# A change to a kernel

A Trainium2 kernel in raw Bass. Each change is traced through the code before it is run; then its result is given, and at the end why.

## The inputs

From the reference program:

~~~python
D_MODEL = 1024
BATCH = 1
SEQ = 512
DEPTH = 1
POOL_WINDOWS = (2, 4, 8, 16)
POOL_WIDTH = D_MODEL // 2
POOL_GROUP = POOL_WIDTH // len(POOL_WINDOWS)
HEAD_DIM = 64
N_HEADS = (D_MODEL // 2) // HEAD_DIM
N_KV_HEADS = 2
ATTN_WIDTH = N_HEADS * HEAD_DIM
KV_WIDTH = N_KV_HEADS * HEAD_DIM
WINDOW = 128
BLOCK = 128
ROPE_THETA = 500000.0
ROT_DIM = HEAD_DIM // 4
MIX_WIDTH = POOL_WIDTH + ATTN_WIDTH
IN_WIDTH = POOL_WIDTH + ATTN_WIDTH + 2 * KV_WIDTH
D_FF = 2816
EPS = 1e-6
NEG_INF = -1e30
NSA_HEADS = 8
NSA_KV_GROUPS = 2
NSA_GROUP = NSA_HEADS // NSA_KV_GROUPS
NSA_WIDTH = NSA_HEADS * HEAD_DIM
NSA_KV_WIDTH = NSA_KV_GROUPS * HEAD_DIM
CMP_BLOCK = 32
CMP_STRIDE = 16
CMP_SPAN = CMP_BLOCK // CMP_STRIDE
CMP_HIDDEN = 256
SLC_BLOCK = 64
SLC_RATIO = SLC_BLOCK // CMP_STRIDE
SLC_TOPK = 16
OVERLAP_W = (1, 2, 2, 2, 1)
WINDOW_2 = 512
WIN_QBLOCK = 128
REL_BUCKETS = 32
REL_MAX_DIST = 128
RWKV_HEADS = 8
RWKV_WIDTH = RWKV_HEADS * HEAD_DIM
LORA_W = 64
LORA_A = 64
def setup_inputs(seed=0):
    out = dict(first_inputs(seed))
    for name, value in second_inputs(seed + 1).items():
        if name != "x":
            out[name + "_2"] = value
    return out
def setup_inputs(seed=0):
    import zlib
    import numpy as np
    out = dict(_drawn_inputs(seed))
    spreads = {}
    factors = {'sinks': 6.346,
     'ffn2_post': 3.291,
     'q_norm_g_2': 8.0,
     'k_norm_g_2': 8.0,
     'cmp_pe_k_2': 8.0,
     'cmp_pe_v_2': 5.617,
     'rwkv_w2_2': 7.624,
     'rwkv_a0_2': 7.147,
     'rwkv_k_k_2': 24.587,
     'rwkv_k_a_2': 4.198,
     'rwkv_ln_g_2': 3.003,
     'rwkv_ln_b_2': 52.203,
     'conv_b_2': 8.0,
     'rel_bias_2': 7.447}
    for name, (base, spread) in spreads.items():
        noise = np.random.default_rng([zlib.crc32(name.encode()), seed]).standard_normal(out[name].shape)
        drawn = base * np.exp(spread * noise) if base else spread * noise
        out[name] = jnp.asarray(drawn.astype(out[name].dtype))
    for name, factor in factors.items():
        out[name] = (out[name] * factor).astype(out[name].dtype)
    return out
~~~

## The kernel

This version passes the check below. Parts that the changes do not touch are left out, as marked.

~~~python
import math
from contextlib import ExitStack
import concourse.bass as bass
from concourse import mybir
F32 = mybir.dt.float32
F32R = mybir.dt.float32r
I32 = mybir.dt.int32
ACT = mybir.ActivationFunctionType
ALU = mybir.AluOpType
AX_X = mybir.AxisListType.X
P = 128
S = 512
D = 1024
KD = D // P
NT = S // P
FF = 2816
KF = FF // P
EPS = 1e-6
NH = 8
HD = 64
# ... lines 21 to 30 left out
STREAM = (("ffn1_up", 2 * KF), ("ffn1_down", 3 * KD), ("w_in", 10), ("w_out", KD), ("ffn2_up", 2 * KF),
          ("ffn2_down", 3 * KD), ("nsa", 11), ("rwkv", 14), ("gates", 2 * KD), ("merge", KD), ("w_out_2", KD),
          ("conv_up", 2 * KF), ("conv_down", 3 * KD), ("end", 0))
FIRST = {}
_n = 0
for _stage, _count in STREAM:
    FIRST[_stage] = _n
    _n += _count
PARAMS = (("ffn1_pre", KD), ("ffn1_post", KD), ("mix_pre", KD), ("mix_post", KD), ("ffn2_pre", KD),
          ("ffn2_post", KD), ("attn_norm", KD), ("ffn_norm", KD), ("pool_scale", 4), ("g_pool", 4),
          ("g_attn", 4), ("sinks", 8), ("eps", 1), ("half_pi", 1), ("inv_freq", 1), ("rot_sign", 1), ("q_norm", 1),
          ("k_norm", 1), ("sees_block", 1), ("mu", 14), ("w0", 4), ("a0", 4), ("k_k", 4), ("k_a", 4), ("r_k", 4),
          ("ln_g", 4), ("ln_b", 4), ("gn_eps", 1), ("ln_256", 1), ("conv_b", 2 * KF), ("conv_w0", 2 * KF),
          ("conv_w1", 2 * KF), ("conv_w2", 2 * KF))
# ... lines 45 to 52 left out
PREPARE_AT = {4: 1, 5: 2, 6: 4, 8: 6}
NFILL, LATE = 14 + 2 * KD, 7
NUNIT = 2 * NT
NORMS = (("ffn1", KD), ("mix", KD), ("pool", 4), ("attn", 4), ("ffn2", KD), ("nsa", KD), ("conv", KD))
# ... lines 57 to 65 stand in the diff
    "pair_read": UPS + (("conv", KF),), "silu": UPS + (("conv", KF),), "a32": UPS + (("conv", 2 * KF),),
    "a_ready": UPS + (("conv", KF),), "sq": OUTS, "acc": OUTS, "y_read": OUTS, "scaled": OUTS,
    "acc_zero": tuple((tag, 1) for tag, _ in OUTS),
    "scores": (("swa", 2 * NUNIT), ("nsa", 10 * NUNIT)), "masked": (("swa", 4 * NUNIT), ("nsa", 10 * NUNIT)),
# ... lines 70 to 80 left out
def build(nc, x, positions, params, const, mix_const, w_pool, w_ffn1_gu, w_ffn1_down, w_in, w_out, w_ffn2_gu,
          w_ffn2_down, w_nsa, nsa_const, rel_bias, distance_code, cmp_pe, cmp_w1, cmp_w2,
          w_rwkv, rwkv_const, rwkv_w2a2, rwkv_g2, w_gates, w_merge, w_out_2, w_conv_up, w_conv_down, out):
    with ExitStack() as ctx:
        def sb(name, shape, dt=F32):
            return ctx.enter_context(nc.sbuf_tensor(name, shape, dt))
        sems = {}
        def sem(name):
            name = SHARED.get(name, (name, 0))[0]
            if name not in sems:
                sems[name] = ctx.enter_context(nc.semaphore(name))
            return sems[name]
        def nth(name, count):
            return sem(name), count + SHARED.get(name, (name, 0))[1]
        with ExitStack() as scope:
            xT = scope.enter_context(nc.sbuf_tensor("xT", [P, KD, S], F32))
# ... lines 97 to 105 left out
        ident, ones = cst[:, 0, :], cst[:, 1, :]
# ... lines 107 to 110 left out
        sq = sb("sq", [P, 2, S])
        acc = sb("acc", [P, S])
        rstd = sb("rstd", [P, S])
        tmp = sb("tmp", [P, 2, S])
# ... lines 115 to 120 left out
        bank = [ctx.enter_context(nc.psum_tensor(f"bank{i}", [P, S], F32)) for i in range(8)]
        with ExitStack() as scope:
            h_hi = scope.enter_context(nc.sbuf_tensor("h_hi", [P, KD, S], F32R))
            h_lo = scope.enter_context(nc.sbuf_tensor("h_lo", [P, KD, S], F32R))
# ... lines 125 to 140 left out
        with ExitStack() as scope:
            def in_a(name, shape, dt=F32):
                return scope.enter_context(nc.sbuf_tensor(name, shape, dt))
            z = in_a("z", [P, 10, S])
            mixed = in_a("mixed", [P, KD, S])
# ... lines 146 to 163 left out
        with ExitStack() as scope:
            with ExitStack() as early:
                def in_e(name, shape, dt=F32):
                    return early.enter_context(nc.sbuf_tensor(name, shape, dt))
# ... lines 168 to 202 left out
        def param(name, k=0):
            return prm[:, COL[name] + k:COL[name] + k + 1]
# ... lines 205 to 229 left out
        def _(sp):
# ... lines 231 to 233 left out
            sp.dma_start(prm[:, :], params).then_inc(sem("params_in"), 16)
# ... lines 235 to 258 left out
            sp.wait_ge(*nth("w_used", FIRST["w_in"]))
# ... lines 260 to 266 left out
            sp.wait_ge(*nth("w_used", FIRST["nsa"]))
# ... lines 268 to 278 left out
            sp.dma_start(x_dram.ap(), xT[:, :, :].rearrange("p a b -> p (a b)")).then_inc(sem("x_out"), 16)
# ... lines 280 to 303 left out
            sp.dma_start(xT[:, :, :].rearrange("p a b -> p (a b)"), x_dram.ap()).then_inc(sem("x_back"), 16)
# ... lines 305 to 314 left out
        def _(pool):
            def split(c, turn, s, width=CHUNK, first=False):
                pool.wait_ge(*nth(f"w_in{s}", (turn + 1) * 16))
                if not first:
                    pool.wait_ge(*nth("w_used", c - RING + 1))
# ... lines 320 to 322 left out
                nc.gpsimd.tensor_tensor(w_lo[:, s, 0:width], raw, w_hi[:, s, 0:width].bitcast(F32),
                                        ALU.subtract).then_inc(sem("w_split"), 1)
# ... lines 325 to 343 left out
            stream(FIRST["ffn1_up"], 2 * KF, first=True)
# ... lines 345 to 347 left out
            stream(FIRST["ffn2_up"], 2 * KF)
# ... lines 349 to 364 left out
            for m in range(4):
# ... lines 366 to 368 left out
                nc.gpsimd.tensor_tensor(o_lo[:, m, :], oA2[:, m, :], o_hi[:, m, :].bitcast(F32), ALU.subtract)\
                    .then_inc(sem("o_ready"), 1)
            for m in range(4):
                pool.wait_ge(*nth("gn_out", m + 1))
                nc.gpsimd.tensor_tensor(o_lo[:, 4 + m, :], yl[:, m, :], o_hi[:, 4 + m, :].bitcast(F32), ALU.subtract)\
                    .then_inc(sem("o_ready"), 1)
            stream(FIRST["merge"] + RING, KD - RING)
            stream(FIRST["w_out_2"], KD)
            stream(FIRST["conv_up"], 2 * KF)
# ... lines 378 to 384 stand in the diff
                    if each:
                        pe.wait_ge(*nth(each, k + 1))
                    hi = w_hi[:, s, (k - w0) * P:(k - w0 + 1) * P]
                    lo = w_lo[:, s, (k - w0) * P:(k - w0 + 1) * P]
# ... lines 389 to 404 stand in the diff
                    body(i, False)
            def ffn_down(tag, c0, read):
                pe.wait_ge(*nth(tag + "_a_ready", KF))
                def body(i, first):
                    for u in range(4):
                        if not first:
                            pe.wait_ge(*nth(read, 4 * i + u - 3))
                        for j, (a, b) in enumerate(DOWN_SPLIT):
                            v = 3 * u + j
                            last = chunk(12 * i + (c0 + v), (c0 + v) % RING, a, b, a_hi, a_lo, bank[4 + u][:, :],
                                         j == 0, j == 2)
                            last.then_inc(sem("w_used"), 1)
                body(0, True)
# ... lines 418 to 426 stand in the diff
                        pe.wait_ge(*nth(read, wait))
                    chunk(c, (c0 + u) % RING, 0, KD, hi, lo, bank[4 + u % 4][:, :], True, True,
                          tag + "_h_ready" if first else None).then_inc(sem("w_used"), 1)
                for u in range(4):
                    tile(c0 + u, u, u == 0 and h_ready)
                with pe.Fori(1, n // 4) as i:
# ... lines 433 to 469 left out
            pe.wait_ge(*nth("const_in", 16))
            for n in range(NT):
                pe.wait_ge(*nth(f"x_in{n}", 16))
                for k in range(KD):
# ... lines 474 to 481 stand in the diff
            nc.tensor.matmul(bank[0][:, :], ones, acc[:, :], start=True, stop=True).then_inc(sem("ffn1_post_sum"), 1)
            sum_squares("mix", KD, "mix_in_sq", "mix_in_sq_used")
            def mix_in(j):
                if j >= 4:
                    pe.wait_ge(*nth("z_read", j - 3 if j < 6 else j))
                c = FIRST["w_in"] + j
                chunk(c, c % RING, 0, KD, h_hi, h_lo, bank[4 + j % 4 if j < 6 else 7][:, :], True, True,
                      "mix_h_ready" if j == 0 else None).then_inc(sem("w_used"), 1)
# ... lines 490 to 532 left out
            sum_squares("pool", 4, "pool_in_sq", "pool_in_sq_used", 7)
            pe.wait_ge(*nth("swa_masked", 4 * len(units)))
            sum_squares("attn", 4, "attn_in_sq", "attn_in_sq_used")
            pe.wait_ge(*nth("swa_out_read", len(units)))
            pe.wait_ge(*nth("pool_in_rstd", 1))
            for k in (0, 4):
                for u in range(4):
                    c = FIRST["w_out"] + u
                    last = chunk(c, c % RING, k, k + 4, h_hi, h_lo, bank[4 + u][:, :], k == 0, k == 4,
                                 "wout_h_ready" if u == 0 else None, w0=0)
                    if k:
                        last.then_inc(sem("w_used"), 1)
            for u in range(4, KD):
                c = FIRST["w_out"] + u
                pe.wait_ge(*nth("wout_y_read", u - 3))
# ... lines 548 to 554 stand in the diff
            nc.tensor.matmul(bank[0][:, :], ones, acc[:, :], start=True, stop=True).then_inc(sem("ffn2_post_sum"), 1)
            sum_squares("nsa", KD, "nsa_in_sq", "nsa_in_sq_used")
            project("nsa", FIRST["nsa"], 11, "zn_read")
            pe.wait_ge(*nth("nsa_small_in", 8 * 16))
# ... lines 559 to 565 left out
            def fill(n=1):
                for f in range(filled[0], filled[0] + n):
                    if f == NFILL - 1:
                        pe.wait_ge(*nth("fill_read", NFILL - LATE + 1))
                    elif 4 <= f <= NFILL - LATE:
                        pe.wait_ge(*nth("fill_read", f - 3 if f < 14 else f))
                    chunk(FIRST["rwkv"] + f, (FIRST["rwkv"] + f) % RING, 0, KD, h_hi, h_lo,
                          bank[fill_bank(f)][:, :], True, True).then_inc(sem("w_used"), 1)
# ... lines 574 to 659 left out
            def nsa_weigh(n, g, unit):
                c0 = 2 * P * (unit % 2)
                dst = bank[6][:, c0:c0 + 2 * P]
# ... lines 663 to 875 left out
            def project_a(m):
                c = FIRST["merge"] + m
                chunk(c, c % RING, 0, 4, o_hi, o_lo, bank[2 * (m % 4)][:, :], True, True)
            def project_b(m):
                c = FIRST["merge"] + m
                chunk(c, c % RING, 4, 8, o_hi, o_lo, bank[2 * (m % 4) + 1][:, :], True, True,
                      "o_ready" if m == 0 else None, w0=0).then_inc(sem("w_used"), 1)
# ... lines 883 to 890 left out
            for m in range(2, KD):
                if m >= 4:
                    pe.wait_ge(*nth("m_ready", m - 3))
                project_a(m)
# ... lines 895 to 901 stand in the diff
            for n in range(NT):
                for h in range(2):
                    for k in range(4):
                        last = nc.tensor.transpose(bank[2 * n + h][:, k * P:(k + 1) * P],
                                                   xT[:, 4 * h + k, n * P:(n + 1) * P], ident)
                    last.then_inc(sem("out_turned"), 1)
        @block.scalar
        def _(act):
            def logs():
                nc.scalar.preload_act_table_set("natural_log_exp_and_others")
            def round_h(tag, k0, n):
                for k in range(n):
                    act.wait_ge(*nth(tag + "_h32", k + 1))
                    nc.scalar.activation(h_hi[:, k0 + k, :], tmp[:, k % 2, :], ACT.Copy).then_inc(sem(tag + "_h_hi"), 1)
            def inv_rms(tag, ready, count, n=D, b=0):
                act.wait_ge(*nth(ready, count))
                nc.scalar.activation(rstd[:, :], bank[b][:, :], ACT.Ln, bias=param("eps"), scale=1.0 / n)\
                    .then_inc(sem(tag + "_ln"), 1)
                act.wait_ge(*nth(tag + "_ln", 1))
                nc.scalar.activation(rstd[:, :], rstd[:, :], ACT.Exp, scale=-0.5).then_inc(sem(tag + "_rstd"), 1)
            def pre_norm_sums(tag, x_ready, count, src, k0, n, b):
                for k in range(n):
                    act.wait_ge(*nth(x_ready, k + 1 if count is None else count))
                    if k >= 2:
                        act.wait_ge(*nth(tag + "_in_sq_used", k - 1))
                    nc.scalar.activation(sq[:, k % 2, :], src[:, k0 + k, :], ACT.Square)\
                        .then_inc(sem(tag + "_in_sq"), 1)
                inv_rms(tag + "_in", tag + "_in_sq_used", n, n * P, b)
# ... lines 930 to 946 stand in the diff
                    act.wait_ge(*nth("w_used", c0 + per * (m + 1)))
                    if m >= 2:
                        act.wait_ge(*nth(tag + "_acc", m - 1))
                    nc.scalar.activation(sq[:, m % 2, :], bank[4 + m % 4][:, :], ACT.Square).then_inc(sem(tag + "_sq"), 1)
# ... lines 951 to 957 stand in the diff
            pre_norm("mix", "ffn1_x_ready")
            nc.scalar.preload_act_table(ACT.Sin)
            act.wait_ge(*nth("angle_step", 10))
            nc.scalar.activation(sin_t[:, :], ang[:, 0, :], ACT.Sin).then_inc(sem("sine"), 1)
            nc.scalar.activation(cos_t[:, :], ang[:, 2, :], ACT.Sin, bias=param("half_pi"), scale=-1.0)\
                .then_inc(sem("sine"), 1)
            logs()
            def copy_in(m):
                act.wait_ge(*nth("w_used", FIRST["w_in"] + m + 1))
                nc.scalar.activation(z[:, m, :], bank[4 + m % 4 if m < 6 else 7][:, :], ACT.Copy)\
# ... lines 968 to 971 left out
            nc.scalar.activation(v_tok[:, :, :].rearrange("p n c -> p (n c)"), bank[6][:, :], ACT.Copy)\
                .then_inc(sem("v_read"), 1)
            units = [(n, g) for n in range(NT) for g in range(2)]
            def exps(n, g, unit):
                width = (2 if n else 1) * P
                act.wait_ge(*nth("swa_masked", 4 * (unit + 1)))
                for h in range(4):
                    s = sc[:, unit % 2, h, 0:width]
                    nc.scalar.activation(s, s, ACT.Exp, bias=small[:, unit % 2, 0, h:h + 1], scale=-1.0,
# ... lines 981 to 984 left out
            def copies(n, g, unit):
# ... lines 986 to 988 left out
                for b in range(2 if n else 1):
                    last = nc.scalar.activation(pT[:, b, :, :].rearrange("p h t -> p (h t)"), bank[4 + b][:, :],
                                                ACT.Copy)
                last.then_inc(sem("swa_turned_read"), 1)
            def store_out(n, g, unit):
                act.wait_ge(*nth("swa_out", unit + 1))
                nc.scalar.activation(mixed[:, 4 + 2 * g:6 + 2 * g, n * P:(n + 1) * P],
                                     bank[6][:, 0:2 * P].rearrange("p (i t) -> p i t", i=2), ACT.Copy)\
# ... lines 997 to 1005 left out
                store_out(n, g, u)
            pre_norm_sums("pool", "pooled", 4, mixed, 0, 4, 7)
            round_h("pool", 0, 4)
# ... lines 1009 to 1015 stand in the diff
            pre_norm("nsa", "ffn2_x_ready")
            for m in range(11):
                act.wait_ge(*nth("w_used", FIRST["nsa"] + m + 1))
                nc.scalar.activation(zn[:, m, :], bank[4 + m % 4][:, :], ACT.Copy).then_inc(sem("zn_read"), 1)
# ... lines 1020 to 1022 left out
            logs()
            filled = [0]
            def fill_out(n=1):
                for f in range(filled[0], filled[0] + n):
                    act.wait_ge(*nth("w_used", FIRST["rwkv"] + f + 1))
# ... lines 1028 to 1030 left out
                    elif f >= 8 and f % 4 == 0 and late < 0:
                        act.wait_ge(*nth(f"fill_out{f // 4 % 2}", 64 * (f // 8)))
                    place = stage[:, f % 8, :] if late < 0 else late_stage[:, late, :]
                    nc.scalar.activation(place, bank[fill_bank(f)][:, :], ACT.Copy).then_inc(sem("fill_read"), 1)
# ... lines 1035 to 1038 left out
            def head_rms(i, width=S):
# ... lines 1040 to 1042 left out
                nc.scalar.activation(tmp[:, i % 2, 0:width], bank[i % 2][:, 0:width], ACT.Ln, bias=param("eps"),
                                     scale=1.0 / HD).then_inc(sem("head_ln"), 1)
                act.wait_ge(*nth("head_ln", i + 1))
                nc.scalar.activation(tmp[:, i % 2, 0:width], tmp[:, i % 2, 0:width], ACT.Exp, scale=-0.5)\
                    .then_inc(sem("head_rstd"), 1)
            for i in range(6):
                nc.scalar.activation(sq[:, i % 2, :], zn[:, i if i < 2 else i + 4, :], ACT.Square)\
# ... lines 1050 to 1058 left out
            for v in range(2):
# ... lines 1060 to 1062 left out
                if v == 0:
# ... lines 1064 to 1067 left out
                    nc.scalar.activation(sq[:, 0, 0:2 * NCMP], kcn[:, :], ACT.Square).then_inc(sem("head_sq"), 1)
# ... lines 1069 to 1076 left out
            def nsa_exps(n, g, unit):
                for i in range(10):
# ... lines 1079 to 1083 left out
                    else:
                        for k in range(2):
                            c = 2 * k + i - 8
                            s = Ec[:, unit % 2, c, 0:8 * n + 7]
                            nc.scalar.activation(s, s, ACT.Exp, bias=stat[:, unit % 2, 0, c:c + 1], scale=-1.0,
# ... lines 1089 to 1091 left out
            def nsa_copies(n, g, unit):
                items = 2 * (n + 1) + 1
                c0 = 2 * P * (unit % 2)
                for x in range(items):
# ... lines 1096 to 1100 left out
                    nc.scalar.activation(p2T[0:rows, k % 2, :, :].rearrange("p h t -> p (h t)"),
                                         bank[4 + k % 2][0:rows, :], ACT.Copy).then_inc(sem("p2T_ready"), 1)
                turn[0] += items
                act.wait_ge(*nth("p2T_used", turn[0]))
                nc.scalar.activation(oA[:, 2 * g:2 * g + 2, n * P:(n + 1) * P],
                                     bank[6][:, c0:c0 + 2 * P].rearrange("p (i t) -> p i t", i=2), ACT.Copy)\
# ... lines 1107 to 1118 left out
                nsa_copies(n, g, u)
            def rw_prepare(m, step):
                if step == 1:
                    act.wait_ge(*nth("lora", m + 1))
# ... lines 1123 to 1129 stand in the diff
                        act.wait_ge(*nth("rw_head_sum", 2 * m))
                    nc.scalar.activation(sq[:, 0, :], pair_sets[m % 2][0][:, :], ACT.Square).then_inc(sem("rw_square"), 1)
                elif step == 3:
                    act.wait_ge(*nth("cumulative", m + 1))
                    nc.scalar.activation(UPTO[:, :], CUM[:, :], ACT.Exp, scale=-KAPPA).then_inc(sem("decays"), 1)
                    nc.scalar.activation(PREV[:, :], PREV[:, :], ACT.Exp, scale=-KAPPA).then_inc(sem("decays"), 1)
                    act.wait_ge(*nth("decays", 3 * m + 2))
                    nc.scalar.activation(INV[:, :], CUM[:, :], ACT.Exp, scale=KAPPA).then_inc(sem("decays"), 1)
                elif step == 5:
                    act.wait_ge(*nth("kk_sum", m + 1))
                    nc.scalar.activation(tmp[:, 0, :], tmp[:, 0, :], ACT.Ln, scale=65536.0).then_inc(sem("kk_ln"), 1)
                    act.wait_ge(*nth("kk_ln", m + 1))
                    nc.scalar.activation(tmp[:, 0, :], tmp[:, 0, :], ACT.Exp, bias=param("ln_256"), scale=-0.5)\
# ... lines 1143 to 1150 left out
            def rw_turned(m, part):
                for i in range(2 * part, 2 * part + 2):
                    act.wait_ge(*nth("rw_turned", 4 * m + i + 1))
                    nc.scalar.activation(flat(pair_sets[m % 2][3 + i][:, :, :]), bank[3 + 4 * (i % 2)][:, :],
                                         ACT.Copy).then_inc(sem("rw_tok"), 1)
            rw_turned(0, 0)
            rw_turned(0, 1)
            for m in range(4):
                if m < 3:
                    rw_prepare(m + 1, 1)
                for k in range(1, 6):
                    for half in range(2):
                        act.wait_ge(*nth("level_x", 10 * m + 2 * (k - 1) + half + 1))
                        nc.scalar.activation(flat(X[:, half, :, :]), bank[0 if half else 4][:, :], ACT.Copy)\
# ... lines 1165 to 1167 left out
                for half in range(2):
                    act.wait_ge(*nth("akv", 2 * m + half + 1))
                    nc.scalar.activation(flat(AkV[:, half, :, :]), bank[0 if half else 4][:, 0:4 * HD], ACT.Copy)\
                        .then_inc(sem("akv_read"), 1)
                for half in range(2):
                    act.wait_ge(*nth("ug", 2 * m + half + 1))
                    nc.scalar.activation(flat(UG[:, half, :, :]), bank[1 if half else 5][:, :], ACT.Copy)\
# ... lines 1175 to 1183 left out
            logs()
            for m in range(4):
                act.wait_ge(*nth("gn_centred", m + 1))
                nc.scalar.activation(gn_work[m], yl[:, m, :], ACT.Square).then_inc(sem("gn_sq"), 1)
            for m in range(4):
                act.wait_ge(*nth("gn_var", m + 1))
                nc.scalar.activation(gn_work[m], bank[m][:, :], ACT.Ln, bias=param("gn_eps"), scale=1.0 / HD)\
                    .then_inc(sem("gn_ln"), 1)
# ... lines 1192 to 1198 stand in the diff
                nc.scalar.activation(sq[:, 0, :], tmp[:, 1, :], ACT.Silu).then_inc(sem("conv_silu"), 1)
        @block.vector
        def _(dve):
            def pre_norm(tag, gain, ready, src=xT, k0=0, n=KD, done=0):
                dve.wait_ge(*nth(tag + "_in_rstd", 1))
                def rest(k):
                    dve.wait_ge(*nth(tag + "_h_hi", k + 1))
                    nc.vector.tensor_tensor(h_lo[:, k0 + k, :], tmp[:, k % 2, :], h_hi[:, k0 + k, :].bitcast(F32),
                                            ALU.subtract).then_inc(sem(ready), 1)
                for k in range(n):
                    if k >= 2 or done:
                        dve.wait_ge(*nth(ready, done + k - 1))
                    nc.vector.scalar_tensor_tensor(tmp[:, k % 2, :], src[:, k0 + k, :], param(gain, k), rstd[:, :],
                                                   ALU.mult, ALU.mult).then_inc(sem(tag + "_h32"), 1)
# ... lines 1213 to 1223 stand in the diff
                            .then_inc(sem(tag + "_a32"), 1)
                        nc.vector.tensor_tensor(sq[:, u, :], tmp[:, u, :], bank[2 * u + 1][:, :], ALU.mult)\
                            .then_inc(sem(tag + "_pair_read"), 1)
                        dve.wait_ge(*nth(tag + "_a32", p + 1))
                        dve.wait_ge(*nth(tag + "_pair_read", p + 1))
                        nc.vector.tensor_tensor(lo, sq[:, u, :], hi.bitcast(F32), ALU.subtract)\
                            .then_inc(sem(tag + "_a_ready"), 1)
                with dve.Fori(0, KF // 2) as i:
                    body(i, False)
            def sum_out(tag):
                nc.vector.memset(acc[:, :], 0.0).then_inc(sem(tag + "_acc_zero"), 1)
                dve.wait_ge(*nth(tag + "_acc_zero", 1))
                for m in range(KD):
                    dve.wait_ge(*nth(tag + "_sq", m + 1))
# ... lines 1238 to 1244 stand in the diff
                    nc.vector.scalar_tensor_tensor(tmp[:, k % 2, :], y[:, k, :], param(gain, k), rstd[:, :],
                                                   ALU.mult, ALU.mult).then_inc(sem(tag + "_scaled"), 1)
# ... lines 1247 to 1260 stand in the diff
            pre_norm("mix", "mix_pre", "mix_h_ready")
            TURN = (6.28125, 0.0019350051879882812, 3.0199159819e-7)
            step = [0]
            def link(ins):
# ... lines 1265 to 1270 left out
            link(nc.vector.tensor_scalar(a0, a0, param("inv_freq"), None, ALU.mult))
            link(nc.vector.tensor_scalar(a1, a0, 1.0 / (2.0 * math.pi), ROUND, ALU.mult, ALU.add))
            link(nc.vector.tensor_scalar(a1, a1, -ROUND, None, ALU.add))
            for part in TURN:
                link(nc.vector.scalar_tensor_tensor(a0, a1, -part, a0, ALU.mult, ALU.add))
# ... lines 1276 to 1279 left out
            nc.vector.tensor_scalar(sin_t[:, :], sin_t[:, :], param("rot_sign"), None, ALU.mult)\
                .then_inc(sem("sine_step"), 1)
            dve.wait_ge(*nth("sine_step", 1))
            for i in range(6):
                dve.wait_ge(*nth("rot_done", i + 1))
                if i < 2:
                    b, r, to, factor = bank[2 * i][:, :], bank[2 * i + 1][:, :], k_rot[:, i, :], 1.0
                else:
                    b, to, factor = z[:, i, :], q_rot[:, i - 2, :], -0.125
# ... lines 1289 to 1291 left out
                nc.vector.scalar_tensor_tensor(tmp[:, 0, :], b, factor, cos_t[:, :], ALU.mult, ALU.mult)\
                    .then_inc(sem("rot_step"), 1)
                nc.vector.scalar_tensor_tensor(tmp[:, 1, :], r, factor, sin_t[:, :], ALU.mult, ALU.mult)\
                    .then_inc(sem("rot_step"), 1)
                dve.wait_ge(*nth("rot_step", 2 * i + 2))
                nc.vector.tensor_tensor(to, tmp[:, 0, :], tmp[:, 1, :], ALU.add).then_inc(sem("rot_used"), 1)
# ... lines 1298 to 1305 left out
            def pool_difference(g):
# ... lines 1307 to 1321 left out
                nc.vector.scalar_tensor_tensor(dif[:, PAD:], win[:, src, 2 * PAD:], 1.0 / (2 << g), u[:, PAD:],
                                               ALU.mult, ALU.subtract).then_inc(sem("pool_diff"), 1)
                dve.wait_ge(*nth("pool_diff", g + 1))
            def pooled(g):
                dve.wait_ge(*nth("pool_product", g + 1))
                nc.vector.tensor_scalar(mixed[:, g, :], bank[7][:, :], param("pool_scale", g), None, ALU.mult)\
                    .then_inc(sem("pooled"), 1)
            units = [(n, g) for n in range(NT) for g in range(2)]
            def mask(n, g, unit):
# ... lines 1331 to 1334 left out
                for h in range(4):
                    e, i = h % 2, h // 2
                    nc.vector.tensor_tensor_reduce(sc[:, unit % 2, h, 0:width],
                                                   bank[2 * (unit % 2) + e][:, i * width:(i + 1) * width],
                                                   band[:, 2 * P - width:], 1.0, param("sinks", 4 * g + h),
                                                   ALU.add, ALU.min, small[:, unit % 2, 0, h:h + 1])\
# ... lines 1341 to 1343 left out
                nc.vector.tensor_tensor(small[:, unit % 2, 2, :], small[:, unit % 2, 0, :], prm[:, c:c + 4],
                                        ALU.subtract).then_inc(sem("swa_sink_arg"), 1)
            def normalise(n, g, unit):
# ... lines 1347 to 1350 left out
                nc.vector.tensor_tensor(sm[:, 3, :], sm[:, 1, :], sm[:, 2, :], ALU.add).then_inc(sem("swa_step"), 1)
# ... lines 1352 to 1362 left out
                if u >= 4:
                    pooled(u - 4)
                if u in (1, 2, 4, 5):
                    pool_difference({1: 0, 2: 1, 4: 2, 5: 3}[u])
# ... lines 1367 to 1374 stand in the diff
            pre_norm("nsa", "attn_norm", "nsa_h_ready")
            dve.wait_ge(*nth("nsa_small_in", 8 * 16))
            nc.vector.memset(rel[32:33, :], 1.0).then_inc(sem("rel_one"), 1)
            job = [0]
# ... lines 1379 to 1395 left out
            for v in range(2):
                dve.wait_ge(*nth("nsa_read", 6))
                for half in range(2):
                    at = slice(8 * half, 8 * half + 8)
                    nc.vector.tensor_tensor(
                        cmp_blocks[v][:, at, :, :],
                        pair[:, v, :, :].rearrange("p g (b j) -> p j g b", j=8)[:, :, :, half:half + NCMP],
                        pe_in[:, v, at].unsqueeze(2).unsqueeze(3).to_broadcast([P, 8, 2, NCMP]), ALU.add)\
                        .then_inc(sem("blocks_ready"), 1)
            for i in range(2):
                dve.wait_ge(*nth("head_rstd", i + 1))
                nc.vector.tensor_tensor(zn[:, i, :], zn[:, i, :], tmp[:, i, :], ALU.mult)\
                    .then_inc(sem("head_rstd_used"), 1)
            for i in range(2, 6):
                dve.wait_ge(*nth("head_rstd", i + 1))
                nc.vector.scalar_tensor_tensor(reverse(qn[:, i - 2, :]), by_tile(zn[:, i + 4, :]), param("q_norm"),
                                               by_tile(tmp[:, i % 2, :]),
# ... lines 1413 to 1421 left out
            for v in range(2):
# ... lines 1423 to 1429 left out
                nc.vector.tensor_tensor(t, t, x, ALU.add).then_inc(sem("gelu_arg"), 1)
# ... lines 1431 to 1508 left out
            def rw_prepare(m, step):
                r_, k_, v_ = pin[:, m, :], pin[:, 4 + m, :], pin[:, 8 + m, :]
                KK, MOD, AR = pair_sets[m % 2][:3]
                if step == 1:
                    dve.wait_ge(*nth("mixed_in", 3 * m + 5))
                    nc.vector.tensor_scalar(KK[:, :], k_, param("k_k", m), None, ALU.mult).then_inc(sem("kk"), 1)
# ... lines 1515 to 1551 left out
            for m in range(4):
# ... lines 1553 to 1571 left out
                for k in range(1, 6):
# ... lines 1573 to 1579 left out
                    for half in range(2):
                        dve.wait_ge(*nth("level_dt", 10 * m + 2 * (k - 1) + half + 1))
                        dve.wait_ge(*nth("dt_ready", 12 * m + 2 * (k - 1) + half + 1))
                        nc.vector.tensor_tensor(DT[:, half, :, :], DT[:, half, :, :], wide(bank[2 if half else 6]),
                                                ALU.add).then_inc(sem("dt_ready"), 1)
# ... lines 1585 to 1604 left out
            for c in range(NCH):
                at = slice(c * C, (c + 1) * C)
                if c < NCH - 1:
                    for e in range(2):
                        rows = slice(64 * e, 64 * e + 64)
                        to, n_ = state[rows, (c + 1) % 2, :, :], pin[rows, 8:12, at]
                        if c:
# ... lines 1612 to 1614 left out
                            link(nc.vector.tensor_tensor(to, bank[2 + e][rows, 0:4 * HD]
                                                         .rearrange("p (m i) -> p m i", m=4), n_, ALU.add))
# ... lines 1617 to 1619 left out
                if c:
                    for e in range(2):
# ... lines 1622 to 1624 left out
                        nc.vector.tensor_tensor(y, y, bank[e][rows, 0:4 * HD].rearrange("p (m i) -> p m i", m=4),
                                                ALU.add).then_inc(sem("walk_read"), 1)
            dve.wait_ge(*nth("walk_read", 2 * (NCH - 1)))
            for m in range(4):
                dve.wait_ge(*nth("gn_sum", m + 1))
                y = yl[:, m, :]
                nc.vector.scalar_tensor_tensor(y, bank[m][:, :], -1.0 / HD, y, ALU.mult, ALU.add)\
                    .then_inc(sem("gn_centred"), 1)
            for m in range(4):
                y = yl[:, m, :]
                dve.wait_ge(*nth("gn_rstd", m + 1))
                link(nc.vector.scalar_tensor_tensor(y, y, param("ln_g", m), gn_work[m], ALU.mult, ALU.mult))
                link(nc.vector.scalar_tensor_tensor(y, y, param("ln_b", m), bonus[:, m, :], ALU.add, ALU.add))
# ... lines 1638 to 1641 left out
            for m in range(KD):
                dve.wait_ge(*nth("w_used", FIRST["merge"] + m + 1))
# ... lines 1644 to 1646 left out
                for j in range(2):
                    link(nc.vector.tensor_tensor(sq[:, j, :], gates[:, KD * j + m, :], bank[b + j][:, :], ALU.mult))
                nc.vector.tensor_tensor(m_hi[:, m, :], sq[:, 0, :], sq[:, 1, :], ALU.add).then_inc(sem("gates_used"), 1)
                dve.wait_ge(*nth("gates_used", m + 1))
                link(nc.vector.tensor_tensor(sq[:, 0, :], sq[:, 0, :], sq[:, 1, :], ALU.add))
                nc.vector.tensor_tensor(m_lo[:, m, :], sq[:, 0, :], m_hi[:, m, :].bitcast(F32), ALU.subtract)\
                    .then_inc(sem("m_ready"), 1)
            dve.wait_ge(*nth("x_back", 16))
            for m in range(KD):
# ... lines 1656 to 1662 stand in the diff
                    for v in range(2):
                        dve.wait_ge(*nth("w_used", FIRST["conv_up"] + 4 * i + 2 * u + v + 1))
                        b, c = bank[2 * u + v], tmp[:, v, :]
# ... lines 1666 to 1678 stand in the diff
                    dve.wait_ge(*nth("conv_value", p + 1))
                    dve.wait_ge(*nth("conv_silu", p + 1))
                    nc.vector.tensor_tensor(hi, tmp[:, 0, :], sq[:, 0, :], ALU.mult).then_inc(sem("conv_a32"), 1)
                    nc.vector.tensor_tensor(sq[:, 1, :], tmp[:, 0, :], sq[:, 0, :], ALU.mult)\
                        .then_inc(sem("conv_a32"), 1)
                    dve.wait_ge(*nth("conv_a32", 2 * p + 2))
                    nc.vector.tensor_tensor(lo, sq[:, 1, :], hi.bitcast(F32), ALU.subtract)\
                        .then_inc(sem("conv_a_ready"), 1)
            conv_pair(0, True)
            with dve.Fori(1, KF // 2) as i:
                conv_pair(i, False)
            for m in range(KD):
                dve.wait_ge(*nth("w_used", FIRST["conv_down"] + 3 * (m + 1)))
                nc.vector.tensor_tensor(xT[:, m, :], xT[:, m, :], bank[4 + m % 4][:, :], ALU.add)\
# ... lines 1693 to 1696 left out
def _layouts(inputs):
# ... lines 1698 to 1702 left out
    def pairs(w):
        b = blocks(w)
        return np.stack([b[:KF], b[KF:]], 1).reshape(2 * KF, P, D)
# ... lines 1706 to 1713 left out
    values = {
        "ffn1_pre": cols("ffn1_pre"), "ffn1_post": cols("ffn1_post"), "mix_pre": cols("mix_pre"),
        "mix_post": cols("mix_post"), "ffn2_pre": cols("ffn2_pre"), "ffn2_post": cols("ffn2_post"),
        "attn_norm": cols("attn_norm_g_2"), "ffn_norm": cols("ffn_norm_g_2"), "pool_scale": cols("pool_scale"),
# ... lines 1718 to 1739 left out
    first = np.arange(16) + 1
# ... lines 1741 to 1752 left out
    before, upto = (s // C == t // C) & (s < t), (s // C == t // C) & (s <= t)
# ... lines 1754 to 1792 left out
~~~

## The check

Each version is built for the chip and then run in the instruction-level simulator with its race detector on. The run must end, and the outputs must be finite and agree with the reference within bounds. A version can fail by a data race, a semaphore race, a deadlock, NaN or inf, wrong values, a read of memory that it has not written, or a refusal by the build. The simulator fills memory that was never written with NaN and refuses most reads of bytes that still belong to an earlier tile. The race detector takes semaphore waits and drains, with what follows from them, as order. Queue order serves between TensorE's matmuls and transposes, except in the row-tile case below; on another engine it does not order a compute instruction's write after an earlier compute instruction's read, whatever the distance. It also counts as data races, when nothing orders them, two engines on one PSUM bank and 32-partition quadrant, reads included; two matmuls from different row tiles of one tiling mode into one bank and quadrant; and two Pool instructions in which different Q7 cores both read or both write the same 16 partitions, the cores being counted from each operand's start partition. A wait on an engine's compute instruction covers its earlier compute instructions. Most reads of SBUF or PSUM bytes last written under another tensor's name are refused, padding included.

## Change 1, to the kernel above

~~~diff
--- before.py
+++ after.py
@@ -57,9 +57,11 @@
 RSQRTS = (("ffn1_in", 1), ("ffn1_post", 1), ("mix_in", 1), ("pool_in", 1), ("attn_in", 1), ("wout_post", 1),
           ("ffn2_in", 1), ("ffn2_post", 1), ("nsa_in", 1), ("head", 7), ("kk", 4), ("gn", 4), ("conv_in", 1))
 UPS = (("ffn1", KF), ("ffn2", KF))
+AHEAD = ("ffn1", "ffn2", "conv")
 OUTS = (("ffn1", KD), ("wout", KD), ("ffn2", KD))
 FAMILIES = {
-    "in_sq": NORMS, "in_sq_used": NORMS, "h32": NORMS, "h_hi": NORMS,
+    "in_sq": NORMS, "in_sq_used": NORMS, "h32": tuple((tag, n) for tag, n in NORMS if tag not in AHEAD),
+    "gate_scaled": UPS, "silu_scaled": UPS, "h_hi": NORMS,
     "h_ready": (("ffn1", KD), ("mix", KD), ("wout", KD), ("ffn2", KD), ("nsa", KD), ("conv", KD)),
     "x_ready": (("start", KD), ("ffn1", KD), ("wout", KD), ("ffn2", KD), ("conv", KD), ("end", KD)),
     "ln": RSQRTS, "rstd": RSQRTS, "post_sum": tuple((tag, 1) for tag, _ in OUTS),
@@ -378,7 +380,7 @@
             stream_down(FIRST["conv_down"])
         @block.tensor
         def _(pe):
-            def chunk(c, s, k0, k1, rhs_hi, rhs_lo, dst, start, stop, each=None, w0=None):
+            def chunk(c, s, k0, k1, rhs_hi, rhs_lo, dst, start, stop, each=None, w0=None, also=None):
                 w0 = k0 if w0 is None else w0
                 pe.wait_ge(*nth("w_split", c + 1))
                 for k in range(k0, k1):
@@ -389,16 +391,21 @@
                     nc.tensor.matmul(dst, hi, rhs_hi[:, k, :], start=start and k == k0, stop=False)
                     nc.tensor.matmul(dst, hi, rhs_lo[:, k, :], start=False, stop=False)
                     last = nc.tensor.matmul(dst, lo, rhs_hi[:, k, :], start=False, stop=stop and k == k1 - 1)
+                    if also:
+                        also(k)
                 return last
             def ffn_up(tag, c0):
+                squares = lambda k: sum_square(k, KD, tag + "_in_sq", tag + "_in_sq_used", 4)
                 def body(i, first):
                     for u in range(2):
                         if not first:
                             pe.wait_ge(*nth(tag + "_pair_read", 2 * i + u - 1))
                         for v in range(2):
                             c = 4 * i + (c0 + 2 * u + v)
+                            begin = first and u == v == 0
                             last = chunk(c, (c0 + 2 * u + v) % RING, 0, KD, h_hi, h_lo, bank[2 * u + v][:, :],
-                                         True, True, tag + "_h_ready" if first and u == v == 0 else None)
+                                         True, True, tag + "_h_ready" if begin else None,
+                                         also=squares if begin else None)
                             last.then_inc(sem("w_used"), 1)
                 body(0, True)
                 with pe.Fori(1, KF // 2) as i:
@@ -418,9 +425,11 @@
                 body(1, False)
             def sum_squares(tag, n, ready, used, b=0):
                 for k in range(n):
-                    pe.wait_ge(*nth(ready, k + 1))
-                    nc.tensor.matmul(bank[b][:, :], ones, sq[:, k % 2, :], start=(k == 0),
-                                     stop=(k == n - 1)).then_inc(sem(used), 1)
+                    sum_square(k, n, ready, used, b)
+            def sum_square(k, n, ready, used, b):
+                pe.wait_ge(*nth(ready, k + 1))
+                nc.tensor.matmul(bank[b][:, :], ones, sq[:, k % 2, :], start=(k == 0),
+                                 stop=(k == n - 1)).then_inc(sem(used), 1)
             def project(tag, c0, n, read, h_ready=True, hi=h_hi, lo=h_lo):
                 def tile(c, u, first, wait=None):
                     if wait is not None:
@@ -474,8 +483,7 @@
                     last = nc.tensor.transpose(bank[k][:, n * P:(n + 1) * P], x_tok[:, n, k * P:(k + 1) * P], ident)
                     if n == NT - 1:
                         last.then_inc(sem("x_turned"), 1)
-            pe.wait_ge(*nth("start_x_ready", 1))
-            sum_squares("ffn1", KD, "ffn1_in_sq", "ffn1_in_sq_used")
+            pe.wait_ge(*nth("start_x_ready", 5))
             ffn_up("ffn1", FIRST["ffn1_up"])
             ffn_down("ffn1", FIRST["ffn1_down"], "ffn1_y_read")
             pe.wait_ge(*nth("ffn1_acc", KD))
@@ -548,7 +556,6 @@
                 chunk(c, c % RING, 0, KD, h_hi, h_lo, bank[u][:, :], True, True).then_inc(sem("w_used"), 1)
             pe.wait_ge(*nth("wout_acc", KD))
             nc.tensor.matmul(bank[0][:, :], ones, acc[:, :], start=True, stop=True).then_inc(sem("wout_post_sum"), 1)
-            sum_squares("ffn2", KD, "ffn2_in_sq", "ffn2_in_sq_used")
             ffn_up("ffn2", FIRST["ffn2_up"])
             ffn_down("ffn2", FIRST["ffn2_down"], "ffn2_y_read")
             pe.wait_ge(*nth("ffn2_acc", KD))
@@ -895,7 +902,7 @@
                 project_b(m)
             pe.wait_ge(*nth("m_ready", KD))
             project("w_out_2", FIRST["w_out_2"], KD, "conv_x_ready", h_ready=False, hi=m_hi, lo=m_lo)
-            sum_squares("conv", KD, "conv_in_sq", "conv_in_sq_used")
+            pe.wait_ge(*nth("conv_x_ready", 5))
             ffn_up("conv", FIRST["conv_up"])
             ffn_down("conv", FIRST["conv_down"], "end_x_ready")
             pe.wait_ge(*nth("end_x_ready", KD))
@@ -930,17 +937,22 @@
             def pre_norm(tag, x_ready, count=None, src=xT, k0=0, n=KD, b=0):
                 pre_norm_sums(tag, x_ready, count, src, k0, n, b)
                 round_h(tag, k0, n)
+            def norm_ahead(tag, gain, x_ready):
+                logs()
+                for k in range(KD):
+                    act.wait_ge(*nth(x_ready, k + 1))
+                    nc.scalar.activation(h_hi[:, k, :], xT[:, k, :], ACT.Copy, scale=param(gain, k))\
+                        .then_inc(sem(tag + "_h_hi"), 1)
+                    if k >= 2:
+                        act.wait_ge(*nth(tag + "_in_sq_used", k - 1))
+                    nc.scalar.activation(sq[:, k % 2, :], xT[:, k, :], ACT.Square).then_inc(sem(tag + "_in_sq"), 1)
+                inv_rms(tag + "_in", tag + "_in_sq_used", KD, b=4)
             def ffn_up(tag):
                 nc.scalar.preload_act_table(ACT.Silu)
-                def body(i, first):
+                with act.Fori(0, KF // 2) as i:
                     for u in range(2):
-                        act.wait_ge(*nth("w_used", FIRST[tag + "_up"] + 4 * i + 2 * u + 1))
-                        if not first:
-                            act.wait_ge(*nth(tag + "_pair_read", 2 * i + u - 1))
-                        nc.scalar.activation(tmp[:, u, :], bank[2 * u][:, :], ACT.Silu).then_inc(sem(tag + "_silu"), 1)
-                body(0, True)
-                with act.Fori(1, KF // 2) as i:
-                    body(i, False)
+                        act.wait_ge(*nth(tag + "_gate_scaled", 2 * i + u + 1))
+                        nc.scalar.activation(tmp[:, u, :], tmp[:, u, :], ACT.Silu).then_inc(sem(tag + "_silu"), 1)
             def copy_out(tag, c0, per, y):
                 logs()
                 for m in range(KD):
@@ -951,7 +963,7 @@
                     nc.scalar.activation(y[:, m, :], bank[4 + m % 4][:, :], ACT.Copy).then_inc(sem(tag + "_y_read"), 1)
             logs()
             act.wait_ge(*nth("params_in", 16))
-            pre_norm("ffn1", "start_x_ready")
+            norm_ahead("ffn1", "ffn1_pre", "start_x_ready")
             ffn_up("ffn1")
             copy_out("ffn1", FIRST["ffn1_down"], 3, yT)
             inv_rms("ffn1_post", "ffn1_post_sum", 1)
@@ -1009,7 +1021,7 @@
             pre_norm("attn", "swa_out_read", len(units), src=mixed, k0=4, n=4)
             copy_out("wout", FIRST["w_out"], 1, mixed)
             inv_rms("wout_post", "wout_post_sum", 1)
-            pre_norm("ffn2", "wout_x_ready")
+            norm_ahead("ffn2", "ffn2_pre", "wout_x_ready")
             ffn_up("ffn2")
             copy_out("ffn2", FIRST["ffn2_down"], 3, yT)
             inv_rms("ffn2_post", "ffn2_post_sum", 1)
@@ -1123,7 +1135,6 @@
                     nc.scalar.activation(SG[:, :], bank[3][:, :], ACT.Sigmoid, bias=param("w0", m))
                     nc.scalar.activation(RATE[:, :], bank[7][:, :], ACT.Sigmoid, bias=param("a0", m))\
                         .then_inc(sem("lora_read"), 1)
-                    logs()
                 elif step == 2:
                     act.wait_ge(*nth("kk", m + 1))
                     if m:
@@ -1192,7 +1203,7 @@
             for m in range(4):
                 act.wait_ge(*nth("gn_ln", m + 1))
                 nc.scalar.activation(gn_work[m], gn_work[m], ACT.Exp, scale=-0.5).then_inc(sem("gn_rstd"), 1)
-            pre_norm("conv", "conv_x_ready")
+            norm_ahead("conv", "ffn_norm", "conv_x_ready")
             nc.scalar.preload_act_table(ACT.Silu)
             with act.Fori(0, KF) as p:
                 act.wait_ge(*nth("conv_pair_read", p + 1))
@@ -1213,11 +1224,22 @@
                     if k:
                         rest(k - 1)
                 rest(n - 1)
+            def low_part(tag, gain, k):
+                dve.wait_ge(*nth(tag + "_h_hi", k + 1))
+                nc.vector.scalar_tensor_tensor(h_lo[:, k, :], xT[:, k, :], param(gain, k), h_hi[:, k, :].bitcast(F32),
+                                               ALU.mult, ALU.subtract).then_inc(sem(tag + "_h_ready"), 1)
             def ffn_up(tag):
+                dve.wait_ge(*nth(tag + "_in_rstd", 1))
                 def body(i, first):
                     for u in range(2):
                         p = 2 * i + u
+                        dve.wait_ge(*nth("w_used", FIRST[tag + "_up"] + 4 * i + 2 * u + 1))
+                        nc.vector.tensor_tensor(tmp[:, u, :], bank[2 * u][:, :], rstd[:, :], ALU.mult)\
+                            .then_inc(sem(tag + "_gate_scaled"), 1)
                         dve.wait_ge(*nth(tag + "_silu", p + 1))
+                        nc.vector.tensor_tensor(tmp[:, u, :], tmp[:, u, :], rstd[:, :], ALU.mult)\
+                            .then_inc(sem(tag + "_silu_scaled"), 1)
+                        dve.wait_ge(*nth(tag + "_silu_scaled", p + 1))
                         dve.wait_ge(*nth("w_used", FIRST[tag + "_up"] + 4 * i + 2 * u + 2))
                         hi, lo = (a[:, bass.ds(p, 1), :].rearrange("q a t -> q (a t)") for a in (a_hi, a_lo))
                         nc.vector.tensor_tensor(hi, tmp[:, u, :], bank[2 * u + 1][:, :], ALU.mult)\
@@ -1238,7 +1260,7 @@
                     if m:
                         dve.wait_ge(*nth(tag + "_acc", m))
                     nc.vector.tensor_tensor(acc[:, :], acc[:, :], sq[:, m % 2, :], ALU.add).then_inc(sem(tag + "_acc"), 1)
-            def post_norm(tag, gain, factor, y):
+            def post_norm(tag, gain, factor, y, after=None):
                 dve.wait_ge(*nth(tag + "_post_rstd", 1))
                 dve.wait_ge(*nth(tag + "_y_read", KD))
                 for k in range(KD):
@@ -1247,14 +1269,20 @@
                     dve.wait_ge(*nth(tag + "_scaled", k + 1))
                     nc.vector.scalar_tensor_tensor(xT[:, k, :], tmp[:, k % 2, :], factor, xT[:, k, :],
                                                    ALU.mult, ALU.add).then_inc(sem(tag + "_x_ready"), 1)
+                    if after and k:
+                        after(k - 1)
+                if after:
+                    after(KD - 1)
+            dve.wait_ge(*nth("params_in", 16))
             for k in range(KD):
                 dve.wait_ge(*nth("x_turned", k + 1))
                 nc.vector.tensor_copy(xT[:, k, :], bank[k][:, :]).then_inc(sem("start_x_ready"), 1)
-            dve.wait_ge(*nth("params_in", 16))
+                if k:
+                    low_part("ffn1", "ffn1_pre", k - 1)
+            low_part("ffn1", "ffn1_pre", KD - 1)
             sinks = prm[:, COL["sinks"]:COL["sinks"] + NH]
             nc.vector.tensor_scalar(sinks, sinks, -1.0, None, ALU.mult).then_inc(sem("sinks_step"), 1)
             dve.wait_ge(*nth("sinks_step", 1))
-            pre_norm("ffn1", "ffn1_pre", "ffn1_h_ready")
             ffn_up("ffn1")
             sum_out("ffn1")
             post_norm("ffn1", "ffn1_post", 0.5, yT)
@@ -1367,8 +1395,7 @@
             pre_norm("pool", "g_pool", "wout_h_ready", src=mixed, n=4)
             pre_norm("attn", "g_attn", "wout_h_ready", src=mixed, k0=4, n=4, done=4)
             sum_out("wout")
-            post_norm("wout", "mix_post", 1.0, mixed)
-            pre_norm("ffn2", "ffn2_pre", "ffn2_h_ready")
+            post_norm("wout", "mix_post", 1.0, mixed, after=lambda k: low_part("ffn2", "ffn2_pre", k))
             ffn_up("ffn2")
             sum_out("ffn2")
             post_norm("ffn2", "ffn2_post", 0.5, yT)
@@ -1656,7 +1683,10 @@
                 dve.wait_ge(*nth("w_used", FIRST["w_out_2"] + m + 1))
                 nc.vector.tensor_tensor(xT[:, m, :], xT[:, m, :], bank[4 + m % 4][:, :], ALU.add)\
                     .then_inc(sem("conv_x_ready"), 1)
-            pre_norm("conv", "ffn_norm", "conv_h_ready")
+                if m:
+                    low_part("conv", "ffn_norm", m - 1)
+            low_part("conv", "ffn_norm", KD - 1)
+            dve.wait_ge(*nth("conv_in_rstd", 1))
             def conv_pair(i, first):
                 for u in range(2):
                     p = 2 * i + u
@@ -1666,13 +1696,20 @@
                         if v == 1 and not (first and u == 0):
                             dve.wait_ge(*nth("conv_silu", p))
                         w = [prm[:, bass.ds(p + (COL[f"conv_{x}"] + KF * v), 1)] for x in ("w0", "w1", "w2", "b")]
-                        nc.vector.tensor_scalar(c, b[:, :], w[2], w[3], ALU.mult, ALU.add)\
+                        if v == 1:
+                            dve.wait_ge(*nth("conv_value", p + 1))
+                        elif not (first and u == 0):
+                            dve.wait_ge(*nth("conv_pair_read", p))
+                        nc.vector.tensor_tensor(acc[:, :], b[:, :], rstd[:, :], ALU.mult)\
                             .then_inc(sem("conv_step"), 1)
-                        dve.wait_ge(*nth("conv_step", 4 * p + 2 * v + 1))
-                        nc.vector.scalar_tensor_tensor(c[:, 1:], b[:, 0:S - 1], w[1], c[:, 1:], ALU.mult, ALU.add)\
+                        dve.wait_ge(*nth("conv_step", 6 * p + 3 * v + 1))
+                        nc.vector.tensor_scalar(c, acc[:, :], w[2], w[3], ALU.mult, ALU.add)\
                             .then_inc(sem("conv_step"), 1)
-                        dve.wait_ge(*nth("conv_step", 4 * p + 2 * v + 2))
-                        last = nc.vector.scalar_tensor_tensor(c[:, 2:], b[:, 0:S - 2], w[0], c[:, 2:], ALU.mult,
+                        dve.wait_ge(*nth("conv_step", 6 * p + 3 * v + 2))
+                        nc.vector.scalar_tensor_tensor(c[:, 1:], acc[:, 0:S - 1], w[1], c[:, 1:], ALU.mult, ALU.add)\
+                            .then_inc(sem("conv_step"), 1)
+                        dve.wait_ge(*nth("conv_step", 6 * p + 3 * v + 3))
+                        last = nc.vector.scalar_tensor_tensor(c[:, 2:], acc[:, 0:S - 2], w[0], c[:, 2:], ALU.mult,
                                                               ALU.add)
                         last.then_inc(sem("conv_pair_read" if v else "conv_value"), 1)
                     hi, lo = (a[:, bass.ds(p, 1), :].rearrange("q a t -> q (a t)") for a in (a_hi, a_lo))
~~~

### Trace

1. Hunks in order.
- Tables: AHEAD added, "h32" loses ffn1/ffn2/conv, "gate_scaled" and "silu_scaled" added.
- PE: `chunk` takes `also`; `ffn_up` interleaves sums of squares into its first chunk on bank 4; `sum_square` is split out; three `sum_squares` calls go; waits become `start_x_ready` 5 and `conv_x_ready` 5.
- ACT: `norm_ahead` writes h_hi from xT times gain, and sq; SiLU runs in place on tmp; one `logs()` goes.
- DVE: `low_part` writes h_lo; `ffn_up` multiplies by rstd twice; `post_norm` takes `after`; params_in moves up; conv scales into acc, with six `conv_step` counts per pair.

2. Arithmetic. h is now x·gain without 1/rms. Does the factor return everywhere? In the FFNs the gate gets `bank[2*u] * rstd` before Silu, and the SiLU result gets rstd again before it meets the up bank, so a = silu(g·r)·r·u. In conv, acc = b·rstd is formed before the shifted taps, so each tap carries its own token's factor; bias w[3] is added after. rstd is [P,S], the ones matmul puts the column sum on every partition. h_lo = x·gain − h_hi uses the same product that ACT rounded. The values agree.

3. Counts in shared families. `_h32` is incremented only in the old `pre_norm`, now used by mix, pool, attn and nsa, matching the reduced tuple. `_h_hi`, `_in_sq`, `_in_sq_used`, `_h_ready` still get 8 per ahead stage. gate_scaled and silu_scaled get 22 per FFN: 11 trips of two, ffn2 offset 22. ACT waits 2i+u+1: trip 0 gives 1,2; trip 5 gives 11,12; trip 10 gives 21,22. Each family keeps one incrementing engine. The whole number of semaphores is not printed.

4. Start of ffn1: can it deadlock? DVE copies k, giving start_x_ready k+1, then runs low_part(k−1), which waits h_hi k. ACT gives h_hi 1,2,3 freely; after h_hi 3 it waits in_sq_used 1. DVE at k=4 issues x_ready 5 before low_part(3) waits for h_hi 4. PE waits only for 5, then needs h_ready 1 (already given) and in_sq 1, and returns used 1. ACT then squares k=2, gives h_hi 4, waits used 2; PE at k=1 has h_ready 2 and in_sq 2. At k=7 PE needs h_ready 8: the trailing low_part(7) needs h_hi 8, which precedes ACT's wait for used 6. It ends. A wait for 6 would have stuck; 5 does not.

5. Banks there. Bank 0 and bank 4 are written by PE after x_ready 5, which covers DVE's reads of banks 0 to 4. Banks 1 to 3 are covered as well. DVE still reads 5, 6, 7, which PE does not touch until ffn_down, after a_ready 22. ACT's Ln on bank 4 precedes in_rstd, hence every a_ready. The bank is clear.

6. conv start. `project` tile 7 waits conv_x_ready 4. DVE m=4 waits w_used of tile 4, adds, gives 5, then low_part(3) waits h_hi 4, stopped behind used 1. PE has finished tile 7 and holds 5, so it enters the chunk and the step 4 sequence repeats. DVE m=5..7 read banks 5 to 7 while PE uses 0 and 4. Banks 0 to 3 were last read by DVE in the merge, covered by m_ready 8. No cycle.

7. ffn2 lost its sum_squares call without a replacement wait. Does the first matmul into bank 0 meet ACT's Ln of wout_post? `"_h_ready" if begin` makes PE wait h_ready 1 before the first matmul; that follows low_part(0), x_ready 1 and wout_post_rstd. Bank 4 was read by copy_out; DVE waited wout_y_read 8 before post_norm. The added `after` starts at k=1: DVE waits h_hi 1, ACT needs x_ready 1. Closed.

8. h_hi and h_lo rewritten. For ffn2 the last PE readers are the w_out chunks, and ACT waited w_used for all eight in copy_out; DVE inherits that through h_hi. For conv, printed readers are the fill chunks, long past. Whether m_hi, m_lo or x_tok share addresses with h_hi or h_lo is decided in left-out allocation lines: h_hi[0] is now written while PE still reads m_hi for later tiles (and x_tok at n=3). The page cannot settle this; nothing printed shows an overlap.

9. sq. Squares k=0,1 have no wait on use. In ffn2 the prior reader is DVE's sum_out, before wout_x_ready 1; in conv it is the merge, before conv_x_ready 1. Squares k≥2 wait used k−1, the sum of k−2. DVE's sq[:,u] in the pair follows in_rstd, hence used 8. The lo subtraction of p−2 is covered by pair p−1's waits on its later pair_read.

10. tmp in ffn_up. Gate write at p: readers at p−2 are DVE's two multiplies, waited as a32 and pair_read p−1. ACT reads and writes between gate_scaled and silu; the in-place multiply is followed by a wait on silu_scaled p+1. For ffn2's first gate, the post_norm reads of tmp precede x_ready 8, which ACT waited on before in_rstd. PE's pair_read wait covers the earlier gate read of bank 2u. Ordered.

11. rstd. ffn2's Ln writes it after used 8, which follows x_ready 8 and all `scaled` reads. The FFN reads end before the post sum that lets ACT rewrite it.

12. conv loop. p=0: acc, step 1, tensor_scalar, step 2, stt, step 3, last gives conv_value 1; v=1 waits conv_value 1 before rewriting acc, then waits 4, 5, 6. p=1: v=0 waits conv_pair_read 1, then 7, 8, 9. p=21: 127 to 132. Each matches 6p+3v+1..3. tmp[:,0] was released by a32, tmp[:,1] by conv_silu p. acc's old PE reader ended at ffn2_post_sum, which ACT waited on.

13. `last.then_inc` is attached to the chunk's last lo matmul although a sum matmul was issued later. w_used then signals that product; PE finishes matmuls in order by the Trainium skill's TensorE page, and the sums read no weight slot. The interleaved groups sit in banks 0 and 4, so the first_mm clear, confined to one bank by the PSUM page, harms neither.

14. Operands. ACTIVATE takes a per-partition scale pointer (ScalarE page); DVE reads one PSUM input per instruction. params_in is waited on by both engines before use. The dropped `logs()` leaves Exp and Ln after Sigmoid; the ScalarE page says a load is placed before each activation that needs one, so this costs time only.

15. Weighing. No printed line yields a fault. The riskiest new access is ACT's early h_hi write in conv and ffn1, where unseen allocation could overlap; for ffn2 the w_used waits of copy_out close it. The tightest order is the wait at 5, which steps 4 and 6 found exact. The forecast is a pass.

Verdict before the run: it passes the check (chance of passing: 77 in 100).

### Result

The version passed the check.

## Why change 1 passed

A near version failed with a data race:

~~~text
RaceCondition: Single-core race (core 0)
WRITE(acc) without proper synchronization with prior op READ(acc) which is DVE instruction #1296, but this WRITE is only synchronized with DVE instructions through #1295.
Prior Instruction I-12137 : DVE TensorScalarPtr wait:S[conv_step]>=3 out=[dt.float32@tmp_set+2:[[1024, 128], [1, 510]]] in=[dt.float32@acc_set:[[512, 128], [1, 510]], dt.float32@prm_set+179:[[311, 128], [1, 1]], dt.float32@tmp_set+2:[[1024, 128], [1, 510]]] op0=AluOpType.mult reverse0=False op1=AluOpType.add reverse1=False apply_transpose=False is_tensor_scalar_addr=False is_scalar_tensor_tensor=True is_tensor_tensor_scan=False negate_second_output=False  update:S[conv_value]++1
[cut]
~~~

From that version to this one:

~~~diff
--- before.py
+++ after.py
@@ -1697,4 +1697,8 @@
                             dve.wait_ge(*nth("conv_silu", p))
                         w = [prm[:, bass.ds(p + (COL[f"conv_{x}"] + KF * v), 1)] for x in ("w0", "w1", "w2", "b")]
+                        if v == 1:
+                            dve.wait_ge(*nth("conv_value", p + 1))
+                        elif not (first and u == 0):
+                            dve.wait_ge(*nth("conv_pair_read", p))
                         nc.vector.tensor_tensor(acc[:, :], b[:, :], rstd[:, :], ALU.mult)\
                             .then_inc(sem("conv_step"), 1)
~~~

In the conv loop every value half and every gate half of a pair rescales its bank into one buffer: `nc.vector.tensor_tensor(acc[:, :], b[:, :], rstd[:, :], ALU.mult)`. The last tap of the value half still reads `acc` when the gate half rewrites it. That tap increments `conv_value`, and `dve.wait_ge(*nth("conv_value", p + 1))` stands before the second write.

The near version lacks the four added lines. Its message names the prior reader: a tap with input `acc_set`, waiting `conv_step` >= 3 and updating `conv_value`, which is the last tap of pair 0's value half. The writer is not named; it is likely pair 0's gate-half multiply. The wait for 3 shows the engine's order reached only the tap before (#1295, against #1296). The deciding rule is the checker's: queue order on the Vector engine does not put a write after an earlier read.

The other branch, `dve.wait_ge(*nth("conv_pair_read", p))`, looks already implied. The previous pair (index p−1) waits `conv_silu` p, and ACT issues that SiLU only after `conv_pair_read` p. Removing that branch alone is not run.

At the start of ffn1 and conv, the wait for 5 lets PE enter before DVE blocks in `low_part`.

On a chip. No chip run of this version is shown, and a pass in the simulator leaves that open.

The trace in hindsight. The forecast was right. Step 12 decided it: it placed both waits before the `acc` rewrites and counted `conv_step` to 127 to 132 at p=21, which recounts as 6·21+1 to 6·21+6. Steps 4 and 6 also hold: `start_x_ready` 5 precedes `low_part(3)`, while 6 would come after it and need used 1. Step 8 left the early h_hi write open on left-out allocation lines, and step 3 left the semaphore total open; the pass settles both for the checker. Step 6's wait of 4 in `project` rests on left-out lines. Step 15 ranked the h_hi write as riskiest, whereas the near version broke at `acc`.

To carry over. To carry over, when a change routes two passes of a Vector-engine loop through one scratch buffer, check that before each rewrite stands a wait that covers the last instruction that read it (on that instruction's semaphore, on a later compute instruction of the engine, or on an increment that another engine issues only after such a wait, as `conv_silu` here) or an explicit drain; a wait on the step before that reader leaves the race.
